# A change to a kernel

A Trainium2 kernel in raw Bass for eight cores. Each change is traced through the code before it is run; then its result is given, and at the end why.

## The inputs

From the reference program:

~~~python
D_MODEL = 1024
BATCH = 32
SEQ = 2048
DEPTH = 1
HEAD_DIM = 64
N_HEADS = D_MODEL // HEAD_DIM
N_HEADS_NA = N_HEADS // 2
N_HEADS_DIL = N_HEADS - N_HEADS_NA
GRID_W = 64
NA_ROWS_MAX = 8
NA_COLS = 16
DIL_PAIRS = ((128, 1), (512, 4), (2048, 16))
ROPE_THETA = 10000.0
N_GROUPS = 4
EXPERTS_PER_GROUP = 8
N_EXPERTS = N_GROUPS * EXPERTS_PER_GROUP
TOP_K_IN_GROUP = 2
D_EXPERT = 512
PLE_DIM = 256
EPS = 1e-6
NEG = -1e30
kernel_name = "hybrid_na_dilated_hiermoe_encoder"
def setup_inputs(seed: int = 0) -> dict:
    key = jax.random.key(seed)
    ks = jax.random.split(key, 23)
    f32 = jnp.float32
    D = D_MODEL
    na_w = N_HEADS_NA * HEAD_DIM
    dil_w = N_HEADS_DIL * HEAD_DIM
    def nrm(k, shape, sc):
        return sc * jax.random.normal(k, shape, f32)
    def gain(k, shape):
        return 1.0 + 0.05 * jax.random.normal(k, shape, f32)
    return {
        "x": nrm(ks[0], (BATCH, SEQ, D), 1.0),
        "p": nrm(ks[1], (DEPTH, BATCH, SEQ, PLE_DIM), 1.0),
        "g_attn": gain(ks[2], (DEPTH, D)),
        "w_qkv": nrm(ks[3], (DEPTH, D, 3 * D), D ** -0.5),
        "q_norm_na": gain(ks[4], (DEPTH, HEAD_DIM)),
        "k_norm_na": gain(ks[5], (DEPTH, HEAD_DIM)),
        "rpb_na": nrm(ks[6], (DEPTH, N_HEADS_NA, 2 * NA_ROWS_MAX - 1, 2 * NA_COLS - 1), 0.5),
        "q_norm_dil": gain(ks[7], (DEPTH, HEAD_DIM)),
        "k_norm_dil": gain(ks[8], (DEPTH, HEAD_DIM)),
        "g_out_na": gain(ks[9], (DEPTH, na_w)),
        "g_out_dil": gain(ks[10], (DEPTH, dil_w)),
        "w_o": nrm(ks[11], (DEPTH, D, D), D ** -0.5),
        "g_ffn": gain(ks[12], (DEPTH, D)),
        "w_router_group": nrm(ks[13], (DEPTH, D, N_GROUPS), D ** -0.5),
        "b_router_group": nrm(ks[14], (DEPTH, N_GROUPS), 0.01),
        "w_router_expert": nrm(ks[15], (DEPTH, N_GROUPS, D, EXPERTS_PER_GROUP), D ** -0.5),
        "b_router_expert": nrm(ks[16], (DEPTH, N_GROUPS, EXPERTS_PER_GROUP), 0.01),
        "w_exp_gate": nrm(ks[17], (DEPTH, N_EXPERTS, D, D_EXPERT), D ** -0.5),
        "w_exp_up": nrm(ks[18], (DEPTH, N_EXPERTS, D, D_EXPERT), D ** -0.5),
        "w_exp_down": nrm(ks[19], (DEPTH, N_EXPERTS, D_EXPERT, D), D_EXPERT ** -0.5),
        "g_ple": gain(ks[20], (DEPTH, D)),
        "w_ple_gate": nrm(ks[21], (DEPTH, D, D), D ** -0.5),
        "w_ple_proj": nrm(ks[22], (DEPTH, PLE_DIM, D), PLE_DIM ** -0.5),
    }
~~~

## The kernel

This version passes the check below. Parts that the changes do not touch are left out, as marked.

~~~python
import contextlib
import heapq
import numpy as np
import concourse.bass as bass
import concourse.mybir as mybir
from concourse.bass_utils import run_bass_kernel_spmd
F32 = mybir.dt.float32
BF16 = mybir.dt.bfloat16
U8 = mybir.dt.uint8
U32 = mybir.dt.uint32
ALU = mybir.AluOpType
AF = mybir.ActivationFunctionType
AX = mybir.AxisListType
S = 2048
D = 1024
# ... lines 16 to 24 stand in the diff
NEGB = -30000.0
class Alloc:
    def __init__(self, name, lo, hi):
        self.name = name
        self.lo = lo
        self.hi = hi
        self.over = []
        self.bufs = []
        self.uses = 0
        self.seen = {}
        self.written = -1
class Buf:
    def __init__(self, name="", alloc=None, excl=False):
        self.name = name
        self.alloc = alloc
        self.last_w = None
        self.pw = []
        self.readers = []
        self.excl = excl
# ... lines 44 to 48 left out
        if alloc is not None:
            alloc.bufs.append(self)
    def users(self):
        u = list(self.readers) + list(self.pw)
        if self.last_w is not None:
# ... lines 54 to 58 left out
        self.count = 0
        self.handle = None
class Tile:
    def __init__(self, pool, name):
        self.pool = pool
        self.buf = Buf(name, excl=True)
        self.buf.tile = self
# ... lines 66 to 69 left out
    def ap(self):
        b0 = self.pool.slots[self.slot]
        return self.pool.psall[:, 512 * b0:512 * (b0 + self.pool.width)]
class Pool:
    def __init__(self, psall, slots, width):
        self.psall = psall
# ... lines 76 to 80 left out
    def head(self):
        while self.next < len(self.order) and self.order[self.next].slot is not None:
# ... lines 83 to 86 left out
class Op:
    __slots__ = ("alts", "deps", "is_dma", "dsem", "nbytes", "prio", "idx", "eng", "fns", "start", "fin", "need_inc",
                 "sem", "val", "succ", "nd", "ts", "te", "first_of", "last_of", "ready", "know", "grp")
# ... lines 90 to 106 left out
class Prog:
    ENGS = ("pe", "act", "dve", "pool", "sp")
    def __init__(self, nc):
        self.nc = nc
        self.E = {"pe": nc.tensor, "act": nc.scalar, "dve": nc.vector, "pool": nc.gpsimd, "sp": nc.sync}
# ... lines 112 to 127 left out
    def op(self, alts, reads=(), writes=(), pwrites=(), dma=None, nbytes=0, prio=None, after=()):
        o = Op(alts, self.prio if prio is None else prio, len(self.ops))
        deps = o.deps
        reads = list(reads)
        writes = list(writes)
        for b in reads:
            if b.alloc is not None:
                assert b.written >= 0, f"{b.name} read before it is written"
                for ov in b.alloc.over:
                    assert ov.written < b.written, f"{b.name} read after {ov.name} was written over it"
# ... lines 138 to 195 left out
    def schedule(self, rate=285e3, lat=1.9):
# ... lines 197 to 219 left out
        left = len(ops)
# ... lines 221 to 233 left out
        while left:
# ... lines 235 to 274 left out
            for a in o.alts:
                ready[a[0]].remove(o)
                if a[0] == e:
                    al = a
# ... lines 279 to 305 left out
    def emit(self, stack, final):
# ... lines 307 to 329 left out
        for e in self.ENGS:
            for k in range(ep[e] + 1):
                handles[(e, k)] = stack.enter_context(nc.semaphore(f"s_{e}_{k}"))
        for s in self.dsems:
            if s.count:
                s.handle = stack.enter_context(nc.semaphore(f"d_{s.name}"))
# ... lines 336 to 368 left out
        for s in final:
            if s.count:
                self.E["sp"].wait_ge(s.handle, s.count)
        self.nwait = nwait
class Arena:
# ... lines 374 to 376 left out
        self.P = P
        self.top = 0
        self.peak = 0
    def alloc(self, shape, dtype, name="", bufs=1):
        isz = 2 if dtype == BF16 else 4
        n = int(np.prod(shape))
        size = (n * isz + 31) // 32 * 32
        off = self.top
        self.top += size
        self.peak = max(self.peak, self.top)
        assert self.top <= self.n, f"SBUF arena overflow at {name}: {self.top} > {self.n}"
        ap = self.t[:, off:off + n * isz].bitcast(dtype)
        if len(shape) == 2:
            ap = ap.rearrange("p (a b) -> p a b", a=shape[0])
        elif len(shape) == 3:
            ap = ap.rearrange("p (a b c) -> p a b c", a=shape[0], b=shape[1])
        al = self.P.alloc_reg(name, off, off + size)
        if bufs == 1:
            return ap, Buf(name, al)
        return ap, [Buf(f"{name}{i}", al) for i in range(bufs)]
# ... lines 397 to 430 left out
def _na_bias(rpb):
# ... lines 432 to 436 left out
    for R in range(4):
        kind = _na_kind(R)
        for blks, n, ms in _na_groups(R):
            vals = np.empty((8, 128, n), np.float32)
            for (I, J, r0, nr, c0, nc_, off) in blks:
# ... lines 442 to 446 left out
                ci = np.clip(kc - c + 15, 0, 30)
# ... lines 448 to 499 left out
def _rope_tables():
    half = 32
    inv = np.float32(10000.0) ** (-(np.arange(half, dtype=np.float32) / np.float32(half)))
    ang = np.arange(S, dtype=np.float32)[:, None] * inv[None, :].astype(np.float32)
# ... lines 504 to 507 left out
def _ck_layout():
    o = 0
    for n, w in (("ident", 128), ("wr", 288), ("brow", 36), ("gA", 8), ("gO", 8), ("gP", 8), ("gF", 8), ("m01", 1),
                 ("m2", 1), ("mneg", 1), ("pcol", 1), ("mhalf", 1), ("desc4", 4), ("desc32", 32), ("iota", NV), ("iotab", 128)):
# ... lines 512 to 515 left out
_CT = {"G4": (0, 512), "sel": (512, 64), "perm": (576, 128), "tri": (704, 128)}
_CT_N = 832
def _const_tables(inp):
# ... lines 519 to 525 left out
    wcat = np.concatenate([f("w_router_group")[0]] + [f("w_router_expert")[0][g] for g in range(4)], axis=1)
# ... lines 527 to 536 left out
    put("pcol", p[:, None])
    put("mhalf", -0.5)
    put("desc4", 4 - np.arange(4)[None, :])
    put("desc32", 32 - np.arange(32)[None, :])
    put("iota", np.arange(NV)[None, :])
    put("iotab", np.arange(128)[None, :])
    ct = np.zeros((128, _CT_N), np.float32)
    for gi, (qn, kn) in enumerate((("q_norm_na", "k_norm_na"), ("q_norm_dil", "k_norm_dil"))):
        for t, n in enumerate((qn, kn)):
            g = f(n).reshape(64)
            for h in range(2):
                for st in range(3):
                    rows = p[row == 4 * st + 2 * t + h]
                    c0 = (2 * gi + t) * 128 + 64 * h
                    ct[rows[:, None], c0 + np.arange(64)[None, :]] = g[None, :]
    for t in range(2):
        for h in range(2):
            for st in range(3):
                ct[64 * h:64 * h + 64, 512 + 32 * t + 4 * st + 2 * t + h] = 1.0
# ... lines 556 to 562 left out
def build_program(nseq=4, NT=7):
    nc = bass.Bass("TRN2", target_bir_lowering=False)
    def din(name, shape):
        return nc.dram_tensor(name, list(shape), F32, kind="ExternalInput").ap()
    def dscr(name, shape, dt):
        return nc.dram_tensor(name, list(shape), dt).ap()
    NCK = 16 * nseq
    NTOK = S * nseq
    x = din("x", [nseq, S, D])
    pin = din("p", [nseq, S, 256])
    w_qkv = din("w_qkv", [D, 3 * D])
    w_o = din("w_o", [D, D])
    w_eg = din("w_eg", [NE, D, 512])
    w_eu = din("w_eu", [NE, D, 512])
    w_ed = din("w_ed", [NE, 512, D])
    w_pg = din("w_pg", [D, D])
    w_pp = din("w_pp", [256, D])
    g_ffn = din("g_ffn", [1, D])
# ... lines 581 to 584 left out
    c_cos = din("c_cos", [128, S])
    c_sin = din("c_sin", [128, S])
    out = nc.dram_tensor("out", [nseq, S, D], F32, kind="ExternalOutput").ap()
    wqk_d = dscr("wqk_d", [8, 128, 2048], BF16)
    wv_d = dscr("wv_d", [128, 8, D], BF16)
    wo_d = dscr("wo_d", [128, 8, D], BF16)
    wpg_d = dscr("wpg_d", [128, 8, D], BF16)
    eb_d = dscr("eb_d", [4, 128, _NA_TOT], BF16)
    vna_d = [dscr(f"vna_d{i}", [S, 768], BF16) for i in range(2)]
    vdl_d = [dscr(f"vdl_d{i}", [4, S, 192], BF16) for i in range(2)]
    x1_d = dscr("x1_d", [NTOK, D], F32)
    h2_d = dscr("h2_d", [NTOK, D], BF16)
    NYR = NE * MR + NT * 128
    tab_d = dscr("tab_d", [128 * NV, 1], U32)
    y_d = dscr("y_d", [NYR, D], F32)
    wx_d = [dscr(f"wx_d{i}", [NE * 128, 4096], BF16) for i in range(3)]
    P = Prog(nc)
    P.tiles = []
    stack = contextlib.ExitStack()
# ... lines 604 to 609 stand in the diff
    def ptile(pool, name=""):
        t = pool.tile(name)
        P.tiles.append(t)
        return t
    DP = "dve"
    FS, FO = 70.0, 0.0
    def d_act(n, small=0.15):
        return small + 0.00084 * n
    def d_dve(n, slow=False):
        return 0.14 + (0.00107 if slow else 0.00055) * n
    def d_pool(n):
        return 0.12 + 0.0021 * n
    def pe(fns, dur, r, w, prio=None):
        return P.op([("pe", dur, fns)], r, w, prio=prio)
    def V(tile, lo=0, hi=None, pat=None, bf=False, rows=None, **kw):
        def f():
            a = tile.ap()
            if bf:
                a = a.bitcast(BF16)
            a = a[:, lo:hi] if rows is None else a[rows, lo:hi]
            return a.rearrange(pat, **kw) if pat else a
        return f
    def trs(t, src, n, idn, bf):
        def one(k):
            o = V(t, k * 128, (k + 1) * 128, bf=bf)
            return lambda e: e.transpose(o(), src(k), idn)
        return [one(k) for k in range(n)]
    def mm(o, l, rh, st, sp):
        return lambda e: e.matmul(o() if callable(o) else o, lhsT=l, rhs=rh, start=st, stop=sp, skip_group_check=True)
    def act(o, i, func, r, w, n, prio=None, **kw):
        return P.op([("act", d_act(n), [lambda e: e.activation(out=R_(o), in_=R_(i), func=func, **kw)])], r, w,
# ... lines 641 to 643 left out
    def tt(o, a, b, opx, r, w, n, slow=True, eng="dve", prio=None):
        f = [lambda e: e.tensor_tensor(out=R_(o), in0=R_(a), in1=R_(b), op=opx)]
        alts = []
        if "dve" in eng:
            alts.append(("dve", d_dve(n, slow), f))
        if "pool" in eng:
            alts.append(("pool", d_pool(n), f))
        return P.op(alts, r, w, prio=prio)
    def square(o, a, r, w, n):
        return P.op([("dve", d_dve(n), [lambda e: e.tensor_tensor(out=o, in0=a, in1=a, op=ALU.mult)]),
                     ("act", d_act(n), [lambda e: e.activation(out=o, in_=a, func=AF.Square)])], r, w)
    def ts(o, a, s1, s2, op0, op1, r, w, n, slow=True, eng="dve", prio=None):
        if s2 is None:
            f = [lambda e: e.tensor_scalar(out=R_(o), in0=R_(a), scalar1=s1, scalar2=None, op0=op0)]
        else:
            f = [lambda e: e.tensor_scalar(out=R_(o), in0=R_(a), scalar1=s1, scalar2=s2, op0=op0, op1=op1)]
        alts = []
        if "dve" in eng:
            alts.append(("dve", d_dve(n, slow), f))
        if "pool" in eng:
            alts.append(("pool", 0.12 + 0.001 * n, f))
        return P.op(alts, r, w, prio=prio)
    def stt(o, a, sc, b, op0, op1, r, w, n, prio=None):
        return P.op([("dve", 0.14 + 0.00118 * n, [lambda e: e.scalar_tensor_tensor(
            out=R_(o), in0=R_(a), scalar=sc, in1=R_(b), op0=op0, op1=op1)])], r, w, prio=prio)
    def cp(o, i, r, w, n, eng="act dve", slow=True, prio=None):
        alts = []
        if "dve" in eng:
            alts.append(("dve", d_dve(n, slow), [lambda e: e.tensor_copy(out=R_(o), in_=R_(i))]))
        if "act" in eng:
            alts.append(("act", d_act(n), [lambda e: e.copy(out=R_(o), in_=R_(i))]))
        if "pool" in eng:
            alts.append(("pool", 0.12 + 0.001 * n, [lambda e: e.tensor_copy(out=R_(o), in_=R_(i))]))
        return P.op(alts, r, w, prio=prio)
    def red(o, i, opx, r, w, n, prio=None):
        return P.op([("dve", d_dve(n, True), [lambda e: e.tensor_reduce(out=R_(o), in_=R_(i), axis=AX.X, op=opx)])],
                    r, w, prio=prio)
    def recip(o, i, r, w, n, prio=None):
        return P.op([("dve", 0.07 + 0.0066 * n, [lambda e: e.reciprocal(out=R_(o), in_=R_(i))])], r, w, prio=prio)
    def gsem(b):
        if b.gsem is None:
            b.gsem = P.sem("g_" + b.name)
        return b.gsem
    def load(o, i, r, w, nbytes, eng="sp", prio=None, after=(), pw=()):
        b = (list(w) + list(pw))[0]
        if eng == "pool":
            lsem = gsem(b)
        else:
            if b.lsem is None:
                b.lsem = P.sem("l_" + b.name)
            lsem = b.lsem
        return P.op([(eng, 0.07 if eng == "sp" else 0.95, [lambda e: e.dma_start(out=o, in_=i)])], r, w, pw,
                    dma=lsem, nbytes=nbytes, prio=prio, after=after)
    def store(o, i, src, pw, nbytes, eng="sp", prio=None):
        if src.ssem is None:
            src.ssem = P.sem("s_" + src.name)
        return P.op([(eng, 0.07, [lambda e: e.dma_start(out=o, in_=i)])], [src], [], pw, dma=src.ssem, nbytes=nbytes,
                    prio=prio)
    def gather(o, src, ix, r, w, nbytes, prio=None):
        return P.op([("pool", 1.25, [lambda e: e.indirect_dma_start(
            out=o, out_offset=None, in_=src, in_offset=bass.IndirectOffsetOnAxis(ap=ix, axis=0))])], r, w,
            dma=gsem(w[0]), nbytes=nbytes, prio=prio)
    ck, bCK = ar.alloc([_CK_N], F32, "ck")
    def C(n):
        o, w = _CK[n]
        return ck[:, o:o + w]
    ident_f = C("ident")
    Wr = C("wr").rearrange("p (k j) -> p k j", j=36)
    ident_b, bIb = ar.alloc([128], BF16, "identb")
    perm_b, bPerm = ar.alloc([128], BF16, "permb")
    tri_b, bTri = ar.alloc([128], BF16, "trib")
    ones_b, bOnes = ar.alloc([128], BF16, "onesb")
    sel_b, bSel = ar.alloc([64], BF16, "selb")
# ... lines 717 to 724 stand in the diff
    Tix, bTix = ar.alloc([NV], U32, "tix")
    Ttl, bTtl = ar.alloc([NT], U32, "ttl")
    Wia, bWia = ar.alloc([NT], U32, "wia")
    six = [ar.alloc([NCK], U32, f"six{k}") for k in range(2)]
    rs_t = [[ar.alloc([16], F32, f"rs{i}_{j}") for j in range(2)] for i in range(2)]
    sm, bSm = ar.alloc([64], F32, "sm", bufs=16)
    persist = ar.top
    dW = {n: Buf(n) for n in [f"wqk{i}" for i in range(8)] + ["wv", "wo", "wpg", "h2d", "yd", "tab"]}
    for i in range(3):
        dW[f"wx{i}"] = Buf(f"wx{i}")
    bEBd = [Buf(f"ebd{i}") for i in range(4)]
    bX1d = [Buf(f"x1d{i}") for i in range(NCK)]
    xT, bXT = ar.alloc([8, S], BF16, "xT", bufs=16)
    oT_lo = ar.top
    oT = ar.t[:, oT_lo:oT_lo + 8 * S * 2].bitcast(BF16).rearrange("p (a b) -> p a b", a=8)
    bOT = []
    for i in range(8):
        bOT += ar.alloc([S], BF16, f"oT{i}", bufs=4)[1]
    csT, bCS = ar.alloc([2, S], BF16, "cs", bufs=2)
    mk, bMk = ar.alloc([_MK_TOT], BF16, "mask")
    wo_lo = ar.top
    EBk = [ar.alloc([2, _NA_LEN[k]], BF16, f"eb{k}") for k in range(3)]
    abr = ar.ring(2, [2, 512], BF16, "ab")
    assert ar.top <= wo_lo + 16384
    ar.top = wo_lo
    Wo = ar.t[:, wo_lo:wo_lo + 16384].bitcast(BF16).rearrange("p (a b) -> p a b", a=8)
    bWo = [ar.alloc([4, D], BF16, f"Wo{i}")[1] for i in range(2)]
    base_T = ar.top
# ... lines 753 to 755 left out
    QK[2] = ar.alloc([2, S], BF16, "QK2", bufs=8)
    lnr = ar.ring(1, [512], F32, "lnr")
    hir = ar.ring(1, [512], BF16, "hi")
    in_hi = ar.top
    QK[0] = ar.alloc([2, S], BF16, "QK0", bufs=8)
    QK[1] = ar.alloc([2, S], BF16, "QK1", bufs=8)
# ... lines 762 to 767 left out
    def vslot(i):
        v_lo = ar.top
# ... lines 770 to 774 left out
        ar.top = v_lo
        v1 = ar.alloc([16, 192], BF16, f"v1_{i}")
        v2 = ar.alloc([16, 192], BF16, f"v2_{i}")
        v3 = ar.alloc([16, 192], BF16, f"v3_{i}")
        Vreg[i] = (vn, vm, v1, v2, v3)
# ... lines 780 to 783 left out
    sqo = [ar.alloc([S], BF16, "sqo", bufs=4)]
    T_hi = ar.top
    ar.top = base_T
    xs = ar.ring(3, [D], F32, "xs")
    xb = ar.ring(2, [D], BF16, "xb")
    Wvn, bWvn = ar.alloc([8, 512], BF16, "wvn")
    vst = ar.ring(2, [4, 192], BF16, "vsn")
    assert ar.top <= in_hi, (ar.top, in_hi)
    ar.top = vlo[1]
    xr = ar.ring(4, [D], F32, "xr")
    x1T = ar.ring(2, [8, 128], F32, "x1T")
    h2 = ar.ring(2, [D], BF16, "h2")
    CUT = 10
    Lg, bL = ar.alloc([16, 36], F32, "Lg", bufs=2)
    assert ar.top <= T_hi, (ar.top, T_hi)
    ar.top = oT_lo + 4 * 4096
    def route_set(n):
        return dict(rsm=ar.alloc([24, n], F32, "rsm", bufs=24), Mb=ar.alloc([32 * n], BF16, "Mb"),
                    rt=ar.ring(5, [n, 32], F32, "rt"), t4=ar.alloc([n, 4], F32, "t4"),
                    tku=ar.alloc([n], U32, "tku"), ixs=[ar.alloc([n], U32, f"ixs{k}_{n}") for k in range(2)])
    RS = [route_set(16)]
    Lr, bLr = ar.alloc([16, 36], F32, "Lr")
    assert ar.top <= oT_lo + 32768
    ar.top = base_T
    RS += [route_set(CUT), route_set(16 - CUT)]
    assert ar.top <= in_hi, (ar.top, in_hi)
    ar.peak = max(ar.peak, T_hi)
    build_program.mem = (persist, base_T, in_hi, T_hi, ar.n)
    assert T_hi <= ar.n, (T_hi, ar.n)
    load(ck, c_keep, [], [bCK], 128 * 4 * _CK_N)
    load(gfb, g_ffn[0:1, :].to_broadcast([128, D]), [], [bGf], 128 * 4096)
    ar.top = oT_lo
    ctmp, bCt = ar.alloc([_CT_N], F32, "ctmp")
    load(ctmp, c_tmp, [], [bCt], 128 * 4 * _CT_N)
    cp(ident_b, ident_f, [bCK], [bIb], 128, "dve")
    cp(perm_b, ctmp[:, 576:704], [bCt], [bPerm], 128, "dve")
    cp(tri_b, ctmp[:, 704:832], [bCt], [bTri], 128, "dve")
    cp(sel_b, ctmp[:, 512:576], [bCt], [bSel], 64, "dve")
    P.op([("pool", 0.2, [lambda e: e.memset(ones_b, 1.0)])], [], [bOnes])
# ... lines 823 to 825 left out
    ts(tokf, C("iota")[:, 0:16], 128.0, C("pcol"), ALU.mult, ALU.add, [bCK], [bTokf], 16)
    G4 = ctmp[:, 0:512].rearrange("p (g f) -> p g f", g=4)
    for g in (0, 2):
        ts(G4[:, g, :], G4[:, g, :], 0.125, None, ALU.mult, None, [bCt], [bCt], 128)
    ghi, bGhi = ar.alloc([4, 128], BF16, "ghi")
    glo, bGlo = ar.alloc([4, 128], F32, "glo")
    cp(ghi, G4, [bCt], [bGhi], 512, "dve")
    tt(glo, G4, ghi, ALU.subtract, [bCt, bGhi], [bGlo], 512)
    ts(glo, glo, C("m2"), None, ALU.mult, None, [bGlo, bCK], [bGlo], 512)
    stt(bcs_b, ghi, C("m01"), glo, ALU.mult, ALU.add, [bGhi, bGlo, bCK], [bBcs], 512)
    tt(Wr, Wr, C("gF").unsqueeze(2).to_broadcast([128, 8, 36]), ALU.mult, [bCK], [bCK], 288)
    assert ar.top <= oT_lo + 2 * 4096
    ar.top = oT_lo + 2 * 4096
# ... lines 839 to 841 left out
    ar.top = oT_lo + 6 * 4096
# ... lines 843 to 847 left out
    def prep_piece(src, col, gain, dst, bd, after=(), only=None, into=None, eng="dve"):
# ... lines 849 to 863 left out
    def prep_eb(pair):
        st = 988
        n = _NA_TOT // st
        def job(q):
            def f(after=()):
                for q_, first in ((q - 1, False), (q, True)):
                    if not 0 <= q_ < n:
                        continue
                    a, b = q_ * st, (q_ + 1) * st
                    f, bf = est_[q_ % 2]
                    g, bg = esb_[q_ % 2]
                    if first:
                        load(f, c_bias[pair][:, a:b], [], [bf], 512 * st, after=after)
                    else:
                        act(g, f, AF.Exp, [bf], [bg], st)
                        store(eb_d[pair][:, a:b], g, bg, [bEBd[pair]], 256 * st)
# ... lines 880 to 890 left out
    def precast(n, after):
        for _ in range(n):
            if not pcq:
                return
            wi, e, src, kk = pcq.pop(0)
# ... lines 896 to 926 left out
        P.prio = 1000 * s
# ... lines 928 to 954 left out
        def f():
            v, bv = vsd[c % 2]
            t = ptile(pM, "v")
            pe([mm(V(t), xT[:, k, c * 128:(c + 1) * 128], Wvd[k // 4][0][:, k % 4, :], k == 0, k == 7)
                for k in range(8)], 1.73, [bXT[c], Wvd[0][1], Wvd[1][1]], [t.buf])
            vw = v.rearrange("p g (t f) -> p g t f", t=3)[:, :, 0::2, :]
            cp(vw, V(t, pat="p (g t f) -> p g t f", g=4, t=2), [t.buf], [bv], 512)
            store(vdl_d[s % 2][:, c * 128:(c + 1) * 128, :].rearrange("g t f -> t g f"), v, bv, [bVD], 265000)
# ... lines 963 to 966 left out
    def proj_steps(s, i):
# ... lines 968 to 976 left out
        def project(t, nb):
            def f():
                pt = ptile(pM, "pj")
                pe([mm(V(pt), w[:, t, k, :], xT[:, k, nb * 512:(nb + 1) * 512], k == 0, k == 7) for k in range(8)],
                   1.73, [bw] + bXT[4 * nb:4 * nb + 4], [pt.buf])
                src = V(pt)
                if na and t == 1:
                    dst, bd = natk(nb), bK[nb]
                    src = V(pt, pat="p (i J j) -> p i J j", i=8, J=4)
                elif na:
                    dst, bd = QT[:, nb * 512:(nb + 1) * 512], bQ[nb]
                elif t == 1:
                    dst, bd = KT[:, nb * 512:(nb + 1) * 512], bK[nb]
                else:
                    dst, bd = rawq[nb]
                raws[(t, nb)] = (dst, bd)
                cp(dst, src, [pt.buf], [bd], 512)
                q, bq = sqr[4 * t + nb]
                if na and t == 1:
                    qv = q.rearrange("p (i J j) -> p i J j", i=8, J=4)
                else:
                    qv = q
                square(qv, dst, [bd], [bq], 512)
# ... lines 1000 to 1014 left out
        def normed(t, nb):
            def f():
                hl, bhl = hlr[i % 2]
                dst, bd = raws[(t, nb)]
                pt = ptile(pM, "bc")
                pe([mm(V(pt), bcs_b[32 * nb:32 * nb + 32, 2 * (0 if na else 1) + t, :], hl[32 * nb:32 * nb + 32, :],
                       True, True)], 0.217, [bhl, bBcs], [pt.buf])
                if na:
                    src = V(pt)
                    if t == 1:
                        src = V(pt, pat="p (i J j) -> p i J j", i=8, J=4)
                    tt(dst, dst, src, ALU.mult, [bd, pt.buf], [bd], 512)
                    return
                m = 4 * t + nb
                ab, bab = abr[m % 2]
                tt(dst, dst, V(pt), ALU.mult, [bd, pt.buf], [bd], 512)
                cs = slice(nb * 512, (nb + 1) * 512)
                tt(ab, dst.unsqueeze(1).to_broadcast([128, 2, 512]), csT[:, :, cs], ALU.mult, [bd] + bCS, [bab], 1024,
                   slow=False, eng=DP)
                rp = ptile(pM, "rp")
                pe([mm(V(rp), ident_b, ab[:, 0, :], True, False), mm(V(rp), perm_b, ab[:, 1, :], False, True)], 0.434,
                   [bab, bIb, bPerm], [rp.buf])
                if t == 1:
                    cp(KT[:, cs], V(rp), [rp.buf], [bK[nb]], 512)
                else:
                    dq = QT.rearrange("p (c r a) -> p c r a", c=4, r=4)[:, :, :, 32 * nb:32 * nb + 32]
                    cp(dq, V(rp, pat="p (a r c) -> p c r a", r=4, c=4), [rp.buf], bQ, 512)
# ... lines 1042 to 1044 left out
    def v_load(s, i, bVN, bVD):
        vn, vm, v1, v2, v3 = Vreg[(i // 2) % 2 if i < 4 else i % 2]
# ... lines 1047 to 1049 left out
        else:
            src = vdl_d[s % 2][i - 4]
# ... lines 1052 to 1056 left out
    def attention(s, i, steps, bVN, bVD, pc):
# ... lines 1058 to 1061 left out
        vn, vm, v1, v2, v3 = Vreg[(i // 2) % 2 if i < 4 else i % 2]
# ... lines 1063 to 1065 left out
        for u in range(4):
# ... lines 1067 to 1123 left out
            for g, (bl, n, mask, bm, bqk_, bvv) in enumerate(groups):
                P.prio = prio + 25.0 * g / ng
                st = ptile(pS, "S")
                fns = []
# ... lines 1128 to 1153 left out
                fns = []
# ... lines 1155 to 1183 left out
        P.prio = 1000 * s + 100 * (i + 1) + 101
        t = ptile(pM, "go")
        fns = []
# ... lines 1187 to 1203 left out
    def out_proj(s, c0, c1):
        (rsa, brsa), (rsb, brsb) = rs_t[s % 2]
        for r in range(c0, c1):
# ... lines 1207 to 1211 left out
            for k0, rs, brs in ((0, rsa, brsa), (4, rsb, brsb)):
                t = ptile(pS, "wo")
                fns = []
# ... lines 1215 to 1245 left out
        P.prio = 1000 * s + 939
        cp(Lr, Lg, bL, [bLr], 576, "dve", slow=False)
    def routing(s, c0, c1, R, Lr, bLr):
# ... lines 1249 to 1254 left out
        def s1(i):
# ... lines 1256 to 1287 left out
        w1, bw1 = RT["w1"]
        w2, bw2 = RT["w2"]
# ... lines 1290 to 1326 left out
    def scatter(r, R, after=()):
        tku, bTku = R["tku"]
        for k in range(2):
            ix, bix = R["ixs"][k]
            P.op([("pool", 1.25, [(lambda ix, r: lambda e: e.indirect_dma_start(
                out=tab_d, out_offset=bass.IndirectOffsetOnAxis(ap=ix[:, r:r + 1], axis=0), in_=tku[:, r:r + 1],
                in_offset=None, bounds_check=bnd, oob_is_err=False))(ix, r)])], [bix, bTku], [],
# ... lines 1334 to 1348 left out
    def eb_load(i):
        for k in range(3):
            e_, be = EBk[k]
            load(e_.rearrange("p h q -> p (h q)"), eb_d[i][:, _NA_OFF[k]:_NA_OFF[k] + 2 * _NA_LEN[k]], [bEBd[i]], [be],
                 512 * _NA_LEN[k])
    for s in range(nseq):
        bVN, bVD = vbufs[s]
        if s == 0:
# ... lines 1357 to 1379 left out
            kw = dict(only=1, eng="pool")
# ... lines 1381 to 1384 left out
        P.prio = 1000 * s + 10
# ... lines 1386 to 1399 left out
        P.prio = 1000 * s + 20
# ... lines 1401 to 1449 left out
    P.prio = 1000 * nseq
    ar.top = persist
# ... lines 1452 to 1468 left out
    ar.peak = max(ar.peak, ar.top)
# ... lines 1470 to 1490 left out
    def expert(W, bW, rows, nt, ntile, orows):
# ... lines 1492 to 1509 left out
        for f in range(4):
            for b in range(nb):
                cs = slice(b * bl, (b + 1) * bl)
                t = ptile(pS, "gu")
                fns = [mm(V(t, 0, bl), wg[:, k, f * 128:(f + 1) * 128], hT[:, k, cs], k == 0, k == 7) for k in range(8)]
# ... lines 1515 to 1540 left out
    def main_rows(e):
        def rows(a, dst, bd):
            n = min(128, MR - 128 * a)
            c = NA_ * e + a
            gather(dst[0:n], h2_d, Tix[0:n, c:c + 1], [bTix, dW["h2d"]], [bd], 2048 * n)
        return rows
    def part_store(o, i, src, nbytes, j):
        key = f"sp{j}"
        if not hasattr(src, key):
            setattr(src, key, P.sem(f"{src.name}_{key}"))
        P.op([("sp", 0.07, [lambda e: e.dma_start(out=o, in_=i)])], [src], [], [dW["yd"]], dma=getattr(src, key),
             nbytes=nbytes)
    def main_out(e):
        def f(a, y, by):
            o = e * MR + 128 * a
            if a < MT - 1:
                store(y_d[o:o + 128, :], y, by, [dW["yd"]], 1 << 19)
            else:
                for hb in range(2):
                    part_store(y_d[o:o + 64, 512 * hb:512 * hb + 512], y[64 * hb:64 * hb + 64, 0:512], by, 1 << 17, hb)
        return f
    def tail_out(g):
        def f(a, y, by):
            o = NE * MR + 128 * g
            part_store(y_d[o:o + 64, :], y[64:128, :], by, 1 << 18, 0)
            part_store(y_d[o + 64:o + 128, :], y[0:64, :], by, 1 << 18, 1)
        return f
    def tail_rows(g):
        def rows(a, dst, bd):
            gather(dst, h2_d, Ttl[:, g:g + 1], [bTtl, dW["h2d"]], [bd], 1 << 18)
        return rows
    for k in range(2):
        P.prio = 1000 * nseq - 1
        wload(k)
    for k, (e, g) in enumerate(order):
        P.prio = 1000 * nseq + 10 * k
# ... lines 1577 to 1580 left out
        if g is None:
            expert(W, bW, main_rows(e), MR, MT, main_out(e))
        else:
            expert(W, bW, tail_rows(g), 128, 1, tail_out(g))
        if e == 0:
            P.prio = 1000 * nseq + 15
            f5c = lambda i, w=64: f5[:, i, 0:w]
            cnt2 = f5c(0).rearrange("p (e a) -> p e a", a=2)
            for a in range(2):
                ts(cnt2[:, :, a], base_t, MR + 128.0 * a, None, ALU.is_gt, None, [bBase], [bf5[0]], 32)
            src = 0
            sh = 1
            while sh < 64:
                d = 1 + (src == 1)
                cp(f5c(d)[:, 0:sh], f5c(src)[:, 0:sh], [bf5[src]], [bf5[d]], 32, "dve")
                tt(f5c(d)[:, sh:64], f5c(src)[:, sh:64], f5c(src)[:, 0:64 - sh], ALU.add, [bf5[src]], [bf5[d]], 64)
                src = d
                sh *= 2
            pos, bpos = f5c(3), bf5[3]
            tt(pos, f5c(src), f5c(0), ALU.subtract, [bf5[src], bf5[0]], [bpos], 64)
            ts(f5c(4), pos, float(NT), None, ALU.is_lt, None, [bpos], [bf5[4]], 64)
            tt(f5c(4), f5c(4), f5c(0), ALU.mult, [bf5[4], bf5[0]], [bf5[4]], 64)
            ts(f5c(5), f5c(4), -1000.0, 1000.0, ALU.mult, ALU.add, [bf5[4]], [bf5[5]], 64)
            tt(pos, pos, f5c(4), ALU.mult, [bpos, bf5[4]], [bpos], 64)
            tt(pos, pos, f5c(5), ALU.add, [bpos, bf5[5]], [bpos], 64)
            tt(f3, C("iota")[:, 0:NT].unsqueeze(2).to_broadcast([128, NT, 64]),
               pos.unsqueeze(1).to_broadcast([128, NT, 64]), ALU.is_equal, [bCK, bpos], [bf3], 64 * NT)
            ev = f5c(6).rearrange("p (e a) -> p e a", a=2)
            cp(ev, C("iota")[:, 0:32].unsqueeze(2).to_broadcast([128, 32, 2]), [bCK], [bf5[6]], 64, "dve")
            tt(f4, f3, f5c(6).unsqueeze(1).to_broadcast([128, NT, 64]), ALU.mult, [bf3, bf5[6]], [bf4], 64 * NT)
            red(f5c(7, NT), f4, ALU.add, [bf4], [bf5[7]], 64 * NT)
            ts(f5c(20, NT), f5c(7, NT), 128.0, C("pcol"), ALU.mult, ALU.add, [bf5[7], bCK], [bf5[20]], NT)
            cp(Wia, f5c(20, NT), [bf5[20]], [bWia], NT, "dve")
            for hb in range(2):
                h = slice(64 * hb, 64 * hb + 64)
                cp(f5[h, 8, 0:64].rearrange("p (e a) -> p e a", a=2),
                   Tlo[h].rearrange("p (e a) -> p e a", a=NA_)[:, :, MT - hb:MT - hb + 2], [bTlo], [bf5[8]], 64, "dve")
            tt(f4, f3, f5c(8).unsqueeze(1).to_broadcast([128, NT, 64]), ALU.mult, [bf3, bf5[8]], [bf4], 64 * NT)
            red(f5c(9, NT), f4, ALU.add, [bf4], [bf5[9]], 64 * NT)
            cp(Ttl, f5c(9, NT), [bf5[9]], [bTtl], NT, "dve")
            posv = pos.rearrange("p (e a) -> p e a", a=2)
            M0, M1 = float(MR), MR + 128.0
            for k in range(2):
                rk, brk = RT[f"rk{k + 1}"]
                ee, bee = RT[f"e{k + 1}"]
                ww, bww = RT[f"w{k + 1}"]
                c_ = lambda i: f5[:, 10 + i, 0:NCK]
                bc_ = lambda i: bf5[10 + i]
                tt(f1, C("iota")[:, 0:32].unsqueeze(1).to_broadcast([128, NCK, 32]),
                   ee.unsqueeze(2).to_broadcast([128, NCK, 32]), ALU.is_equal, [bCK, bee], [bf1], 32 * NCK)
                for a in range(2):
                    tt(f2, f1, posv[:, :, a].unsqueeze(1).to_broadcast([128, NCK, 32]), ALU.mult, [bf1, bpos], [bf2],
                       32 * NCK)
                    red(c_(a), f2, ALU.add, [bf2], [bc_(a)], 32 * NCK)
                ts(c_(2), rk, M0, None, ALU.is_ge, None, [brk], [bc_(2)], NCK)
                ts(c_(3), rk, M1, None, ALU.is_ge, None, [brk], [bc_(3)], NCK)
                tt(c_(1), c_(1), c_(0), ALU.subtract, [bc_(1), bc_(0)], [bc_(1)], NCK)
                tt(c_(1), c_(1), c_(3), ALU.mult, [bc_(1), bc_(3)], [bc_(1)], NCK)
                tt(c_(0), c_(0), c_(1), ALU.add, [bc_(0), bc_(1)], [bc_(0)], NCK)
                ts(c_(4), c_(0), float(NT), None, ALU.is_lt, None, [bc_(0)], [bc_(4)], NCK)
                ts(c_(5), rk, M1 + 128.0, None, ALU.is_lt, None, [brk], [bc_(5)], NCK)
                tt(c_(4), c_(4), c_(5), ALU.mult, [bc_(4), bc_(5)], [bc_(4)], NCK)
                ts(c_(5), c_(4), -1.0, 1.0, ALU.mult, ALU.add, [bc_(4)], [bc_(5)], NCK)
                tt(c_(5), c_(5), c_(2), ALU.mult, [bc_(5), bc_(2)], [bc_(5)], NCK)
                ts(c_(5), c_(5), -1.0, 1.0, ALU.mult, ALU.add, [bc_(5)], [bc_(5)], NCK)
                stt(c_(6), ee, M0, rk, ALU.mult, ALU.add, [bee, brk], [bc_(6)], NCK)
                stt(c_(7), c_(0), 128.0, rk, ALU.mult, ALU.add, [bc_(0), brk], [bc_(7)], NCK)
                stt(c_(7), c_(3), -128.0, c_(7), ALU.mult, ALU.add, [bc_(3), bc_(7)], [bc_(7)], NCK)
                ts(c_(7), c_(7), NE * M0 - M0, None, ALU.add, None, [bc_(7)], [bc_(7)], NCK)
                tt(c_(7), c_(7), c_(6), ALU.subtract, [bc_(7), bc_(6)], [bc_(7)], NCK)
                tt(c_(7), c_(7), c_(2), ALU.mult, [bc_(7), bc_(2)], [bc_(7)], NCK)
# ... lines 1652 to 1658 stand in the diff
    ar.top = max(ar.top, B_hi)
    Wpg, bWpg = ar.alloc([8, D], BF16, "wpg")
    ar.top = persist
    y1r = ar.ring(4, [D], F32, "y1")
    y2r = ar.ring(4, [D], F32, "y2")
    plr = ar.ring(3, [256], BF16, "pl")
    pTr = ar.ring(3, [2, 128], BF16, "pT")
    xbr = ar.ring(2, [D], BF16, "xb2")
    xTr = ar.ring(2, [8, 128], BF16, "x2T")
    sgr = ar.ring(2, [D], F32, "sg")
    outr = ar.ring(3, [D], F32, "ot")
    assert ar.top <= F_lo
    ar.peak = max(ar.peak, ar.top)
    P.prio = 1000 * nseq + 500
    load(Wpg, wpg_d, [dW["wpg"]], [bWpg], 2 << 20)
    load(Wpp, w_pp.rearrange("(k p) n -> p k n", p=128), [], [bWpp], 1 << 20, eng="pool")
    for m in range(NCK):
        P.prio = 1000 * nseq + 510 + m
# ... lines 1677 to 1686 left out
        load(x2, x1_d[m * 128:(m + 1) * 128, :], [bX1d[m]], [bx2], 1 << 19)
        load(pl, pin[s].rearrange("(a r) j -> r a j", r=16)[r], [], [bpl], 1 << 17, eng="pool")
        gather(y1, y_d, six[0][0][:, m:m + 1], [six[0][1], dW["yd"]], [by1], 1 << 19)
        gather(y2, y_d, six[1][0][:, m:m + 1], [six[1][1], dW["yd"]], [by2], 1 << 19)
        stt(x2, y1, RT["w1"][0][:, m:m + 1], x2, ALU.mult, ALU.add, [by1, bx2, RT["w1"][1]], [bx2], 1024)
        stt(x2, y2, RT["w2"][0][:, m:m + 1], x2, ALU.mult, ALU.add, [by2, bx2, RT["w2"][1]], [bx2], 1024)
        q = 8 + m % 4
        sv = sm[:, 4 * q:4 * q + 1]
        act(sg, x2, AF.Square, [bx2], [bsg, bSm[q]], 1300, accum_out=sv)
        rv = sm[:, 4 * q + 2:4 * q + 3]
        rstd(q)
        cp(xb2, x2, [bx2], [bxb2], 1024, "pool act")
        t = ptile(pM, "ct")
        pe(trs(t, (lambda b_: lambda k: b_[:, k * 128:(k + 1) * 128])(xb2), 8, ident_b, True), 0.45, [bxb2, bIb],
           [t.buf])
        cp(xT2, V(t, pat="p (k q) -> p k q", bf=True, k=8), [t.buf], [bxT2], 1024)
        t = ptile(pM, "cp")
        pe(trs(t, (lambda b_: lambda k: b_[:, k * 128:(k + 1) * 128])(pl), 2, ident_b, True), 0.12, [bpl, bIb],
           [t.buf])
        cp(pT, V(t, 0, 256, "p (k q) -> p k q", bf=True, k=2), [t.buf], [bpT], 256)
        t = ptile(pS, "cg")
        pe([mm(V(t, 512 * hb, 512 * hb + 512), xT2[:, k, :],
               Wpg[:, k, 512 * hb:512 * hb + 512], k == 0, k == 7) for hb in range(2) for k in range(8)], 3.46,
           [bxT2, bWpg], [t.buf])
        act(sg, V(t), AF.Sigmoid, [t.buf, bSm[q]], [bsg], 1100, scale=rv)
        for hb in range(2):
            hs = slice(512 * hb, 512 * hb + 512)
            t = ptile(pV, "cq")
            pe([mm(V(t), pT[:, k, :], Wpp[:, k, hs], k == 0, k == 1) for k in range(2)], 0.44,
               [bpT, bWpp], [t.buf])
            tt(ot[:, hs], V(t), sg[:, hs], ALU.mult, [t.buf, bsg], [bot], 512)
        tt(ot, ot, x2, ALU.add, [bot, bx2], [bot], 1024, eng=DP)
# ... lines 1719 to 1724 stand in the diff
def _host_inputs(inp, nseq, ncores):
    f32 = lambda a: np.ascontiguousarray(np.asarray(a, dtype=np.float32))
    ck, ct = _const_tables(inp)
    cos, sin = _rope_tables()
    shared = {
        "w_qkv": f32(inp["w_qkv"][0]),
        "w_o": f32(inp["w_o"][0]),
        "w_eg": f32(inp["w_exp_gate"][0]),
        "w_eu": f32(inp["w_exp_up"][0]),
        "w_ed": f32(inp["w_exp_down"][0]),
        "w_pg": f32(inp["w_ple_gate"][0]),
        "w_pp": f32(inp["w_ple_proj"][0]),
        "g_ffn": f32(inp["g_ffn"]).reshape(1, D),
        "c_keep": ck,
        "c_tmp": ct,
        "c_bias": _na_bias(f32(inp["rpb_na"])[0]),
        "c_mask": _dil_masks(),
        "c_cos": cos,
# ... lines 1743 to 1747 left out
    for i in range(ncores):
        m = dict(shared)
        m["x"] = xs[i * nseq:(i + 1) * nseq]
        m["p"] = ps_[i * nseq:(i + 1) * nseq]
        maps.append(m)
    return maps
def kernel(**inputs):
    B = np.asarray(inputs["x"]).shape[0]
    nseq = B // NCORES
    nc = build_program(nseq=nseq)
    maps = _host_inputs(inputs, nseq, NCORES)
    res = run_bass_kernel_spmd(nc, maps, core_ids=list(range(NCORES)))
    outs = [np.asarray(r["out"], dtype=np.float32) for r in res.results]
    return np.concatenate(outs, axis=0)
~~~

## The check

Each version is built for the chip and then run in the instruction-level simulator with its race detector on. The run must end, and the outputs must be finite and agree with the reference within bounds. A version can fail by a data race, a semaphore race, a deadlock, NaN or inf, wrong values, a read of memory that it has not written, or a refusal by the build. The simulator fills memory that was never written with NaN and refuses most reads of bytes that still belong to an earlier tile.

## Change 1, to the kernel above

~~~diff
--- before.py
+++ after.py
@@ -16,9 +16,9 @@
 NCORES = 8
 EPS = 1e-6
 NE = 32
-MR = 576
-MT = 5
-NA_ = 7
+MR = 64
+MT = 1
+NA_ = 3
 NV = NE * NA_
 SEM_EPOCH = 12000
 BIG = 1e30
@@ -604,6 +604,7 @@
     ar = Arena(nc, P, stack, 207 * 1024)
     bnd = stack.enter_context(nc.gpsimd.register("bnd"))
     nc.gpsimd.reg_mov(bnd, 128 * NV - 1)
+    left = {e: stack.enter_context(P.E[e].register(f"left_{e}")) for e in P.ENGS}
     psall = stack.enter_context(nc.psum_tensor("psall", [128, 4096], F32))[:, :]
     pS = Pool(psall, [0, 2], 2)
     pM = pV = Pool(psall, [4, 5, 6, 7], 1)
@@ -717,8 +718,10 @@
     bcs_b, bBcs = ar.alloc([4, 128], BF16, "bcsb")
     gfb, bGf = ar.alloc([D], F32, "gfb")
     RT = {}
-    for n in ("rk1", "rk2", "e1", "e2", "w1", "w2"):
+    for n in ("rk1", "rk2", "e1", "e2", "w1", "w2", "v1", "v2"):
         RT[n] = ar.alloc([NCK], F32, n)
+    left_t, bLeft = ar.alloc([4], F32, "left")
+    flag, bFlag = ar.alloc([1], U32, "flag")
     base_t, bBase = ar.alloc([32], F32, "base")
     Tlo, bTlo = ar.alloc([NV], F32, "tlo")
     tokf, bTokf = ar.alloc([16], F32, "tokf")
@@ -1652,7 +1655,19 @@
                 tt(c_(7), c_(7), c_(6), ALU.add, [bc_(7), bc_(6)], [bc_(7)], NCK)
                 tt(c_(7), c_(7), c_(5), ALU.mult, [bc_(7), bc_(5)], [bc_(7)], NCK)
                 cp(six[k][0], c_(7), [bc_(7)], [six[k][1]], NCK, "dve")
+                vv, bvv = RT[f"v{k + 1}"]
+                ts(c_(8), c_(5), -1.0, 1.0, ALU.mult, ALU.add, [bc_(5)], [bc_(8)], NCK)
+                tt(vv, ww, c_(8), ALU.mult, [bww, bc_(8)], [bvv], NCK)
+                red(left_t[:, k:k + 1], c_(8), ALU.add, [bc_(8)], [bLeft], NCK)
                 tt(ww, ww, c_(5), ALU.mult, [bww, bc_(5)], [bww], NCK)
+            tt(left_t[:, 2:3], left_t[:, 0:1], left_t[:, 1:2], ALU.add, [bLeft], [bLeft], 1)
+            left_b, bLb = left_t[:, 3:4].bitcast(BF16)[:, 0:1], bLeft
+            cp(left_b, left_t[:, 2:3], [bLeft], [bLb], 1, "dve")
+            t = ptile(pM, "left")
+            pe([mm(V(t, 0, 1), ones_b, left_b, True, True)], 0.1, [bOnes, bLb], [t.buf])
+            cp(flag, V(t, 0, 1), [t.buf], [bFlag], 1, "dve")
+            for e_ in P.ENGS:
+                P.op([(e_, 0.2, [(lambda r: lambda e: e.reg_load(r, flag[0:1, 0:1]))(left[e_])])], [bFlag], [])
     ar.top = F_lo
     x2r = ar.ring(4, [D], F32, "x2")
     Wpp, bWpp = ar.alloc([2, D], BF16, "wpp")
@@ -1719,6 +1734,128 @@
         store(out[s].rearrange("(a r) d -> r a d", r=16)[r], ot, bot, [], 1 << 19)
     P.schedule()
     P.emit(stack, [outr[i][1].ssem for i in range(3)])
+    ar.top = persist
+    al = lambda shape, dt, n: ar.alloc(shape, dt, n)[0]
+    cf = al([8], F32, "o_cf")
+    ci = al([8], U32, "o_ci")
+    oh = al([NCK], F32, "o_oh")
+    ot_ = al([NCK], F32, "o_ot")
+    s6 = [al([NCK], F32, f"o_s{k}") for k in range(2)]
+    sel = al([8], F32, "o_sel")
+    h2c = al([D], BF16, "o_h2")
+    hTc = al([8, 128], BF16, "o_hT")
+    x2c = al([D], F32, "o_x2")
+    yc = [al([D], F32, f"o_y{k}") for k in range(2)]
+    plf = al([256], F32, "o_plf")
+    plb = al([256], BF16, "o_plb")
+    pTc = al([2, 128], BF16, "o_pT")
+    wc = [al([4096], BF16, f"o_w{k}") for k in range(3)]
+    slc = al([128], BF16, "o_sl")
+    aTc = al([4, 128], BF16, "o_aT")
+    xbc = al([D], BF16, "o_xb")
+    sgc = al([D], F32, "o_sg")
+    Wpg2 = al([8, D], BF16, "o_wpg")
+    Wpp2 = al([2, D], BF16, "o_wpp")
+    osem = nc.alloc_semaphore("osem")
+    V_, G_, A_, T_ = nc.vector, nc.gpsimd, nc.scalar, nc.tensor
+    def step(e, *fns):
+        for i, f in enumerate(fns):
+            if i and e is not T_:
+                e.drain()
+            f()
+        nc.all_engine_barrier()
+    def moves(e, *fns):
+        for f in fns:
+            f().then_inc(osem, 16)
+        e.wait_ge(osem, 16 * len(fns))
+        e.sem_clear(osem)
+        nc.all_engine_barrier()
+    def fetch(o, src, ix):
+        return lambda: G_.indirect_dma_start(out=o, out_offset=None, in_=src,
+                                             in_offset=bass.IndirectOffsetOnAxis(ap=ix, axis=0))
+    def vts(o, i, s1, s2, op0, op1):
+        kw = {} if op1 is None else dict(op1=op1)
+        return lambda: V_.tensor_scalar(out=o, in0=i, scalar1=s1, scalar2=s2, op0=op0, **kw)
+    def vtt(o, a, b, op):
+        return lambda: V_.tensor_tensor(out=o, in0=a, in1=b, op=op)
+    def vcp(o, i):
+        return lambda: V_.tensor_copy(out=o, in_=i)
+    def vstt(o, a, sc, b, op0, op1):
+        return lambda: V_.scalar_tensor_tensor(out=o, in0=a, scalar=sc, in1=b, op0=op0, op1=op1)
+    def tmm(o, l, r, st, sp):
+        return lambda: T_.matmul(o, lhsT=l, rhs=r, start=st, stop=sp, skip_group_check=True)
+    def ttr(o, i):
+        return lambda: T_.transpose(o, i, ident_b)
+    ps = lambda b, n=512: psall[:, 512 * b:512 * b + n]
+    psb = lambda b: psall[:, 512 * b:512 * b + 512].bitcast(BF16)
+    pcol = C("pcol")
+    flat = lambda a: a.rearrange("s t j -> (s t) j")
+    regs = bass.RegisterHandles([left[e] for e in P.ENGS]) if hasattr(bass, "RegisterHandles") else [
+        left[e] for e in P.ENGS]
+    with nc.If(nc.snap(regs, min_val=0, max_val=4 * S * 2) > 0):
+        nc.all_engine_barrier()
+        moves(nc.sync, lambda: nc.sync.dma_start(out=Wpg2, in_=wpg_d))
+        moves(G_, lambda: G_.dma_start(out=Wpp2, in_=w_pp.rearrange("(k p) n -> p k n", p=128)))
+        step(V_, vcp(s6[0], six[0][0]), vcp(s6[1], six[1][0]), lambda: V_.memset(cf[:, 0:1], 0.0))
+        with nc.Fori(0, NCK):
+            nc.all_engine_barrier()
+            fns = [vts(cf[:, 1:2], cf[:, 0:1], 128.0, pcol, ALU.mult, ALU.add),
+                   vcp(ci[:, 0:1], cf[:, 1:2]),
+                   vts(cf[:, 2:3], pcol, 16.0, cf[:, 0:1], ALU.mult, ALU.add)]
+            for j in range(1, nseq):
+                fns += [vts(cf[:, 3:4], cf[:, 0:1], 16.0 * j, 2032.0, ALU.is_ge, ALU.mult),
+                        vtt(cf[:, 2:3], cf[:, 2:3], cf[:, 3:4], ALU.add)]
+            fns += [vcp(ci[:, 1:2], cf[:, 2:3]),
+                    vts(oh, C("iota")[:, 0:NCK], cf[:, 0:1], None, ALU.is_equal, None)]
+            for j, a in enumerate([RT[n][0] for n in ("w1", "w2", "v1", "v2", "e1", "e2")] + s6):
+                fns += [vtt(ot_, oh, a, ALU.mult),
+                        (lambda j: lambda: V_.tensor_reduce(out=sel[:, j:j + 1], in_=ot_, axis=AX.X, op=ALU.add))(j)]
+            fns += [vcp(ci[:, 2:4], sel[:, 6:8]), lambda: V_.memset(cf[:, 4:5], 0.0)]
+            step(V_, *fns)
+            moves(G_, fetch(h2c, h2_d, ci[:, 0:1]), fetch(x2c, x1_d, ci[:, 0:1]), fetch(yc[0], y_d, ci[:, 2:3]),
+                  fetch(yc[1], y_d, ci[:, 3:4]), fetch(plf, flat(pin), ci[:, 1:2]))
+            step(V_, vcp(plb, plf), *[vstt(x2c, yc[k], sel[:, k:k + 1], x2c, ALU.mult, ALU.add) for k in range(2)])
+            step(T_, *[ttr(psb(0)[:, 128 * k:128 * k + 128], h2c[:, 128 * k:128 * k + 128]) for k in range(8)],
+                 *[ttr(psb(1)[:, 128 * k:128 * k + 128], plb[:, 128 * k:128 * k + 128]) for k in range(2)])
+            step(V_, vcp(hTc, psb(0).rearrange("p (k q) -> p k q", k=8)),
+                 vcp(pTc, psb(1)[:, 0:256].rearrange("p (k q) -> p k q", k=2)))
+            with nc.Fori(0, NE):
+                nc.all_engine_barrier()
+                step(V_, vts(cf[:, 5:6], cf[:, 4:5], 128.0, pcol, ALU.mult, ALU.add), vcp(ci[:, 4:5], cf[:, 5:6]),
+                     vts(cf[:, 6:7], sel[:, 4:5], cf[:, 4:5], sel[:, 2:3], ALU.is_equal, ALU.mult),
+                     vts(cf[:, 7:8], sel[:, 5:6], cf[:, 4:5], sel[:, 3:4], ALU.is_equal, ALU.mult),
+                     vtt(cf[:, 6:7], cf[:, 6:7], cf[:, 7:8], ALU.add),
+                     vts(cf[:, 4:5], cf[:, 4:5], 1.0, None, ALU.add, None))
+                moves(G_, *[fetch(wc[k], wx_d[k], ci[:, 4:5]) for k in range(3)])
+                wgc = [wc[k].rearrange("p (k f) -> p k f", k=8) for k in range(2)]
+                wdc = wc[2].rearrange("p (f d) -> p f d", f=4)
+                for f in range(4):
+                    step(T_, *[tmm(ps(2 + m, 128), wgc[m][:, k, 128 * f:128 * f + 128], hTc[:, k, :], k == 0, k == 7)
+                               for m in range(2) for k in range(8)])
+                    step(A_, lambda: A_.activation(out=slc, in_=ps(2, 128), func=AF.Silu))
+                    step(V_, vtt(aTc[:, f, :], ps(3, 128), slc, ALU.mult))
+                step(T_, *[tmm(ps(4 + hb), aTc[:, f, :], wdc[:, f, 512 * hb:512 * hb + 512], f == 0, f == 3)
+                           for hb in range(2) for f in range(4)])
+                step(V_, *[vstt(x2c[:, 512 * hb:512 * hb + 512], ps(4 + hb), cf[:, 6:7],
+                                x2c[:, 512 * hb:512 * hb + 512], ALU.mult, ALU.add) for hb in range(2)])
+            nc.all_engine_barrier()
+            step(A_, lambda: A_.activation(out=sgc, in_=x2c, func=AF.Square, accum_out=sm[:, 0:1]))
+            step(G_, lambda: G_.tensor_scalar(out=sm[:, 2:3], in0=sm[:, 0:1], scalar1=1.0 / D, scalar2=EPS,
+                                              op0=ALU.mult, op1=ALU.add),
+                 lambda: G_.tensor_tensor(out=sm[:, 2:3], in0=sm[:, 2:3], in1=C("mhalf"), op=ALU.pow))
+            step(V_, vcp(xbc, x2c))
+            step(T_, *[ttr(psb(0)[:, 128 * k:128 * k + 128], xbc[:, 128 * k:128 * k + 128]) for k in range(8)])
+            step(V_, vcp(hTc, psb(0).rearrange("p (k q) -> p k q", k=8)))
+            step(T_, *[tmm(ps(2 + hb), hTc[:, k, :], Wpg2[:, k, 512 * hb:512 * hb + 512], k == 0, k == 7)
+                       for hb in range(2) for k in range(8)],
+                 *[tmm(ps(4 + hb), pTc[:, k, :], Wpp2[:, k, 512 * hb:512 * hb + 512], k == 0, k == 1)
+                   for hb in range(2) for k in range(2)])
+            step(A_, lambda: A_.activation(out=sgc, in_=psall[:, 1024:2048], func=AF.Sigmoid, scale=sm[:, 2:3]))
+            step(V_, vtt(sgc, psall[:, 2048:3072], sgc, ALU.mult), vtt(x2c, x2c, sgc, ALU.add),
+                 vts(cf[:, 0:1], cf[:, 0:1], 1.0, None, ALU.add, None))
+            moves(G_, lambda: G_.indirect_dma_start(
+                out=flat(out), out_offset=bass.IndirectOffsetOnAxis(ap=ci[:, 1:2], axis=0), in_=x2c, in_offset=None))
+        nc.all_engine_barrier()
     build_program.info = dict(nops=len(P.ops), nwait=P.nwait, nsem=P.nsem, peak=ar.peak, makespan=P.makespan)
     build_program.prog = P
     return nc
~~~

### Trace

1. Diff, in order.
- Constants: `MR` 576→64, `MT` 5→1, `NA_` 7→3, so `NV` 224→96. They resize `tab_d`, `y_d`, `Tix`, `Tlo` and iota.
- One register per engine, `left[e]`.
- Persistent buffers `v1`, `v2`, `left_t`, `flag`.
- After the slot arithmetic: `c_(8)`, `vv`, a count, one pM tile, `flag`, five `reg_load`s.
- After `P.emit`: an arena overlay from `persist`, semaphore `osem`, and an `If` holding a 64-trip loop with a 32-trip loop inside, over PSUM banks 0–5.

2. Do the constants keep their relations? Before, `NA_ = MT + 2` and `MR = 128*(MT-1)+64`; now 3 = 1+2 and 64 = 0+64. `main_rows` takes a=0, n=64, column 3e. `main_out` at a=0 fails `a < MT - 1` (0<0) and uses the split half-tile store, rows 64e to 64e+63. The tail copy reads Tlo columns 1:3 for hb=0 and 0:2 for hb=1, inside 3. `tail_out` swaps halves as for 576. The table holds 384 slots per expert, and the largest served rank is `M1 + 128.0` = 320. The body choosing `nb`, `bl` and the half-tile arrangement is left out, as is the rank clamp before the scatter. `bnd` and `oob_is_err=False` are printed, but do not alone show the clamp.

3. Is iota still wide enough? The widest use is `C("iota")[:, 0:NCK]`, 64 ≤ 96. Persistent space: Tix and Tlo lose 512 B each and iota 512 B; v1, v2 add 512 B and left, flag 64 B. It shrinks. `F_lo` comes from unprinted lines, so `assert ar.top <= F_lo` cannot be totalled.

4. Tails at the new load. With 8192 tokens and two choices, the mean count per expert is about 512, so nearly all 64 candidates want a tail and positions run 0..63. Only 0..6 pass `is_lt NT`; the rest become 1000. Expert 3, for example, has tail 6 and then 1000. A second-tail row there gets c_(0)=1000, c_(4)=0, c_(5)=0, and index 0. The arithmetic stays finite. Row 0 of `y_d` belongs to expert 0's main store, so it is written.

5. Is the leftover weight taken before the old weight is masked? `tt(vv, ww, c_(8))` precedes `tt(ww, ww, c_(5))`, so vv is w for unserved and 0 for served. `c_(8)` is f5[18]; f5[20] is already used, so the index exists. `bLeft` is one buffer, ordering the two reductions, the sum and the bf16 copy.

6. Count. The per-partition sum is at most 2·64 = 128, exact in bf16. `ones_b` [128,128] against [128,1] gives the total in every partition, in one fp32 PSUM column. The DVE copy to U32 is a legal PSUM read. At most 16384, matching `max_val`. The five `reg_load` ops name `bFlag` as read, so each depends on the copy. How emit waits for a producer on the same engine is not printed; it matters for the DVE load.

7. Could the extra pM tile block the pool? Its inputs are DVE work and `ones_b`; none waits for a later expert tile. No cycle appears.

8. The overlay from `persist`: are its bytes still in use? SP waits at the end of emit for the output stores, then every engine meets the barrier inside the `If`. The last output rows depend on the last gathers, matmuls and adds. The stores to `out` are therefore finished before a scatter rewrites them. The overlay is roughly 72 KB above a small persist, under 207 KB. `sm`, RT, `six`, `ck` and `ident_b` lie below `persist`.

9. `osem`. First move: 16, wait 16, clear, barrier. Five gathers: 80, wait 80. Three weights: wait 48. Waiting for the full sum means no DMA is outstanding at the clear, so the shared-semaphore hazard the Trainium skill describes (a later DMA filling an earlier count) does not arise. The issuer clears after its own wait, before the barrier.

10. `step` puts a drain between dependent operations on V, A and G. The skill says a same-engine read after write on VectorE is unsafe without a wait, and that a drain waits for the engine to go idle. The last operation is followed by `all_engine_barrier`; its internals are not printed, though the language describes such barriers as drain plus wait. PE matmuls inside a step complete in program order.

11. Indices, m=0, 17, 63. m=0: token p, output row 16p. m=17: token 2176+p, output 16p+17+2032 = 2048+16p+1, sequence 1, r=1. m=63: 16p+63+3·2032 = 6144+16p+15. These match the `(a r)` view. In the inner loop e goes from 0 to 31; `ci[:,4:5]` is 128e+p, while `ci[:,1:2]` survives for the scatter. cf4 is zeroed in each outer trip and incremented after its uses.

12. PSUM. Eight bf16 transposes fill bank 0 (2048 B); two go in bank 1. Gate and up use banks 2 and 3, their groups finishing one after another; the down products use 4 and 5. Each group begins with start, so stale bits are cleared. No accumulation group is open beside another in one bank. VectorE operations take a single PSUM tensor. GpSimd's compute operations touch only SBUF `sm` and constants. The barrier separates PE writes from reads, so no collision.

13. Values. `h2_d` already feeds the experts; `wx_d` rows of 4096 are gathered at 128e+p, the same form as Wia. x2 receives the served part by w and the unserved by v, then the same square, power −0.5, gate, projection and add. All rows of `out` are rewritten, with equal results for served tokens. Are the tables complete for every expert? The precast drain and gate/up/down order are left out; the printed main path depends on the same tables.

14. Builder forms. `cf` pointer scalars are fp32 in pairs; the casting load of `w_pp` is issued from gpsimd, where the skill places casting DMAs. `nc.snap(regs, ...)` over several registers and `nc.Fori` have no printed body, so they are a residual build risk.

15. Forecast: a pass. The riskiest access is the overlay and rewriting of `out`; the SP final wait followed by the first `nc.all_engine_barrier()` closes it. Remaining doubt lies in the hidden expert layout, the space assertion and the control-flow builders.

Verdict before the run: it passes the check (chance of passing: 67 in 100).

### Result

The version failed with a semaphore race.

~~~text
SemaphoreRace: Pool (I-30055) drains, which waits for semaphore $225  to reach 16, the software DGE's count for the DMAs it queued on it, but the semaphore is at 0 after being decremented or cleared by Pool (I-30046) without a dma_reset: on hardware Pool is still waiting (dma_reset the semaphore before clearing it).
~~~

## Trying a fix

The message names two Pool instructions: I-30046 cleared semaphore $225, and I-30055 later drains. The drain waits for the software DGE's recorded count of 16, but the semaphore is at 0. The change's `moves` issues DMAs with `then_inc(osem, 16)`, waits for the full sum and runs `e.sem_clear(osem)`. One Pool DMA makes 16; the first such call is the load of `Wpp2`, which is likely the move reported. The wait shows that the data landed, but the clear leaves the DGE's record at 16. The drain after it, likely in the following `nc.all_engine_barrier()`, then waits for a count that is gone. A repair has to drop that record after the wait and before the clear. Inside `moves` it covers every Pool load, fetch and scatter, in both loops. The SP move has no software DGE record.

~~~diff
--- before.py
+++ after.py
@@ -1769,4 +1769,6 @@
             f().then_inc(osem, 16)
         e.wait_ge(osem, 16 * len(fns))
+        if e is G_:
+            e.dma_reset(range(osem.num, osem.num + 1))
         e.sem_clear(osem)
         nc.all_engine_barrier()
~~~

After the full wait no DMA is outstanding, so the reset drops a record already satisfied, and the clear starts the next move at 0 on both sides. The range holds the one number of `osem`, so no other semaphore is touched. The counts 16, 80 and 48 stay, and the SP move keeps its plain clear. The risks are the handle's number attribute and a fault in the loops or the overlay that the first failure hid. Chance of passing: 66 in 100.

The patched version passed the check.

The run confirms that resetting the software DGE's record before the clear removes the reported race, and that nothing behind it in the program fails the check; the patched version was not run on a chip. The patch cures the fault at its source. It adds a reset but no wait or barrier, and gives up no part of the change. That the reported drain is the barrier's stays a likelihood. The printed code shows no second place to mend.

## Why change 1 failed

The deciding rule comes from the message: this Pool drain waits for the software DGE's count for the DMAs it queued on the semaphore, so a semaphore that Pool-issued DMAs increment needs a `dma_reset` before it is cleared if such a drain follows. Before the change the printed lines cleared no semaphore, so nothing in them took back a count that the software DGE had recorded. The message says `on hardware Pool is still waiting`, so by its words a chip would hang.

The trace in hindsight. Step 9 went wrong. It counted 16, 80 and 48 correctly and concluded "no DMA is outstanding at the clear". That settles whether the data landed, but it assumed that a met wait leaves nothing else depending on the semaphore. The software DGE's own count was not considered.

The printed code had both halves: `e.sem_clear(osem)` on the Pool queue, and directly behind it `nc.all_engine_barrier()`, which step 10 itself described as drain plus wait. The missing link, what a Pool drain waits for, came with the message. With it, following Pool past the clear leads to the failure, most likely at the first `moves(G_, ...)`, whose single DMA fits the count of 16.

Step 9 also treated the SP load and the Pool DMAs alike ("The issuer clears after its own wait"), although only the Pool ones go through the software DGE. The patched version keeps that plain clear for SP and passes. Step 14 looked at the `w_pp` load for its cast alone. Step 15 then ranked the overlay as the riskiest access and missed the clear.

The sums in steps 3, 8 and 11 hold on recount. Step 2 is off by one: `ts(c_(5), rk, M1 + 128.0, None, ALU.is_lt, ...)` is strict, so 320 is the bound and the largest rank that can be served is 319; this has no part in the failure.

To carry over. When a change clears a semaphore that Pool-issued DMAs increment, check for a dma_reset before the clear and follow Pool to its next drain, even if a full wait came before.
